# A change to a kernel

A Trainium2 kernel in Tile for eight cores. Each change is traced through the code before it is run; then its result is given, and at the end why.

## The inputs

From the reference program:

~~~python
D_MODEL = 1024
BATCH = 1
SEQ = 512
DEPTH = 2
GRID_W = 64
CTX_LEN = 256
N_MIXERS = 3
N_MOD = 9
D_FF = 2816
MACARON_W = 0.5
NORM_EPS = 1e-6
NEG_INF = -1e9
DA_HEADS = 8
DA_HEAD_DIM = 64
DA_Q_BLOCK = 128
ROPE_BASE = 10000.0
ROPE_PAIRS = DA_HEAD_DIM // 4
NA_HEADS = 16
NA_HEAD_DIM = D_MODEL // NA_HEADS
NA_ROWS = 8
NA_COLS = 16
RW_HEAD = 64
RW_HEADS = D_MODEL // RW_HEAD
RW_DECAY_LORA = 64
RW_AAA_LORA = 64
RW_GATE_LORA = 160
RW_LN_EPS = 64e-5
kernel_name = 'hybrid_diffattn_natten_rwkv7_dit'
_drawn_inputs = setup_float32
def setup_float32(seed: int = 0) -> dict:
    key = jax.random.key(0)
    ks = iter(jax.random.split(key, 48))
    f32 = jnp.float32
    D, F = D_MODEL, D_FF
    n_a, n_b, n_c = [len(range(m, DEPTH, N_MIXERS)) for m in range(N_MIXERS)]
    def nrm(shape, scale):
        return jax.random.normal(next(ks), shape, f32) * scale
    def gain(shape):
        return 1.0 + nrm(shape, 0.05)
    return {
        'x': nrm((BATCH, SEQ, D), 1.0),
        'c': nrm((BATCH, D), 1.0),
        'ctx': nrm((BATCH, CTX_LEN, D), 1.0),
        'c_ctx': nrm((D,), 1.0),
        'ada_w': nrm((DEPTH, D, N_MOD * D), 0.5 * D ** -0.5),
        'ada_b': nrm((DEPTH, N_MOD * D), 0.02),
        'norm_g': gain((DEPTH, 6, D)),
        'ffn_w_in': nrm((DEPTH, 2, D, 2 * F), D ** -0.5),
        'ffn_w_out': nrm((DEPTH, 2, F, D), F ** -0.5),
        'da_w_in': nrm((n_a, D, 3 * D), D ** -0.5),
        'da_w_out': nrm((n_a, D, D), D ** -0.5),
        'da_lambda': nrm((n_a, 4, DA_HEAD_DIM), 0.1),
        'da_subln_g': gain((n_a, 2 * DA_HEAD_DIM)),
        'na_w_in': nrm((n_b, D, 3 * D), D ** -0.5),
        'na_w_out': nrm((n_b, D, D), D ** -0.5),
        'na_rpb': nrm((n_b, NA_HEADS, 2 * NA_ROWS - 1, 2 * NA_COLS - 1), 0.2),
        'rw_mu': jax.random.uniform(next(ks), (n_c, 6, D), f32),
        'rw_w_in': nrm((n_c, D, 3 * D), D ** -0.5),
        'rw_w_out': nrm((n_c, D, D), D ** -0.5),
        'rw_w0': jax.random.uniform(next(ks), (n_c, 2, D), f32, -6.0, -1.0),
        'rw_w1': nrm((n_c, 2, D, RW_DECAY_LORA), D ** -0.5),
        'rw_w2': nrm((n_c, 2, RW_DECAY_LORA, D), 0.1 * RW_DECAY_LORA ** -0.5),
        'rw_a0': nrm((n_c, 2, D), 0.1),
        'rw_a1': nrm((n_c, 2, D, RW_AAA_LORA), D ** -0.5),
        'rw_a2': nrm((n_c, 2, RW_AAA_LORA, D), RW_AAA_LORA ** -0.5),
        'rw_g1': nrm((n_c, D, RW_GATE_LORA), D ** -0.5),
        'rw_g2': nrm((n_c, RW_GATE_LORA, D), RW_GATE_LORA ** -0.5),
        'rw_k_k': 0.85 + nrm((n_c, D), 0.05),
        'rw_k_a': gain((n_c, D)),
        'rw_r_k': nrm((n_c, RW_HEADS, RW_HEAD), 0.1),
        'rw_ln_g': gain((n_c, D)),
        'rw_ln_b': nrm((n_c, D), 0.02),
    }
def setup_float32(seed=0):
    import zlib
    import numpy as np
    out = dict(_drawn_inputs(seed))
    spreads = {}
    factors = {'da_subln_g': 3.453, 'na_rpb': 5.283}
    for name, (base, spread) in spreads.items():
        noise = np.random.default_rng([zlib.crc32(name.encode()), seed]).standard_normal(out[name].shape)
        drawn = base * np.exp(spread * noise) if base else spread * noise
        out[name] = __import__('jax').numpy.asarray(drawn.astype(out[name].dtype))
    for name, factor in factors.items():
        out[name] = (out[name] * factor).astype(out[name].dtype)
    return out
def setup_inputs():
    return {k: jnp.asarray(v).astype(jnp.bfloat16) for k, v in setup_float32(0).items()}
~~~

## The kernel

This version passes the check below. Parts that the changes do not touch are left out, as marked.

~~~python
import math
import numpy as np
import ml_dtypes
import concourse.bass as bass
from concourse import mybir
FP = mybir.dt.float32
BF = mybir.dt.bfloat16
ACT = mybir.ActivationFunctionType
ALU = mybir.AluOpType
AX = mybir.AxisListType
GROUPS = [list(range(8))]
EPS = 1e-6
FSH = 352
FCH = [(0, 128), (128, 128), (256, 96)]
LAM_INIT = 0.8 - 0.6 * math.exp(0.0)
WIN0 = [0, 8, 24, 32]
def input_shard_spec():
    ax = ("core_a", "core_b", "hbm")
    return {"x": (None, ax, None), "ctx": (None, ax, None)}
def _bf(a):
    return np.ascontiguousarray(a.astype(np.float32)).astype(ml_dtypes.bfloat16)
def _rope_tables():
    t = np.arange(512)
    pos = np.stack([t // 64, t % 64], axis=0).astype(np.float32)
    freq = (10000.0 ** (-np.arange(16, dtype=np.float32) / 16)).astype(np.float32)
    cos = np.zeros((128, 512), np.float32)
    sin = np.zeros((128, 512), np.float32)
    for p in range(128):
        axis, pair = (p % 64) // 32, p % 16
        ang = pos[axis] * freq[pair]
        cos[p], sin[p] = np.cos(ang), np.sin(ang)
    return cos, sin
def _perm():
    m = np.zeros((128, 128), np.float32)
    for d in range(128):
        if (d % 32) < 16:
            m[d + 16, d] = -1.0
        else:
            m[d - 16, d] = 1.0
    return m
def _window_onehot():
    w = np.zeros((32, 64, 32), np.float32)
    for c in range(64):
        start = min(max(c - 8, 0), 48)
        for k in range(32):
            kc = WIN0[c // 16] + k
            if start <= kc < start + 16:
                w[kc - c + 15, c, k] = 1.0
            else:
                w[31, c, k] = -1e9
    return w.reshape(32, 2048)
class Kern:
    def __init__(self, tc, ins, outs):
        self.tc, self.nc, self.ins, self.out = tc, tc.nc, ins, outs[0]
    def exchange(self, out, in_, stream, **pat):
        with self.tc.collective(replica_groups=GROUPS, shared_outs=[out], sems=1, stream=stream) as cc:
            inc = cc.remote_dma_broadcast_einops(out, in_, remote_sem=cc.sems[0], **pat)
            cc.wait_inc(cc.sems[0], inc, acquire=[out])
    def plan_loads(self):
        self.flight, self.window, self.limit, self.per = [], False, 620000, 1
        self.todo, self.have, self.gate, self.slots, self.tag_of, self.stop = [], {}, None, {}, {}, ("ada", "s", 0)
        self.plan_ada("p", 0, 0, 384)
        self.plan_win(0, 0)
        self.plan_wout(0, 0)
        self.plan_ada("q", 0, 3072, 384)
        self.plan_qkv("da", 0)
        self.plan_ada("s", 0, 6144, 384)
        self.plan_wo("da", 0)
        self.plan_win(0, 1)
        self.plan_wout(0, 1)
        self.plan_ada("r", 1, 0, 1152)
        self.plan_win(1, 0)
        self.plan_wout(1, 0)
        self.plan_qkv("na", 1)
        self.plan_wo("na", 1)
        self.plan_win(1, 1)
        self.plan_wout(1, 1)
    def plan(self, key, shape, tag, bufs, pieces):
        self.slots.setdefault(tag, bufs)
        def first():
            self.slots[tag] -= 1
            self.tag_of[key] = tag
            self.have[key] = self.wp.tile(shape, BF, name=tag, tag=tag, bufs=bufs)
        for i, f in enumerate(pieces):
            self.todo.append((key, tag, first if i == 0 else None, f))
    def after_gate(self, d):
        if self.gate is not None:
            self.tc.add_manual_dep(d.ins, self.gate.ins.name, mybir.DependencyInfo(mybir.DependencyClass.Sync, mybir.DependencyReason.DATA), reason="paced load")
    def pop(self, i=0):
        key, tag, first, f = self.todo.pop(i)
        if first:
            first()
        o, src = f(self.have[key])
        d = self.nc.sync.dma_start(out=o, in_=src)
        self.after_gate(d)
        size = math.prod(o.shape)
        if self.window:
            left = self.limit - size
            for f, n in reversed(self.flight):
                left -= n
                if left < 0:
                    self.tc.add_manual_dep(d.ins, f.ins.name, mybir.DependencyInfo(mybir.DependencyClass.Sync, mybir.DependencyReason.DATA), reason="loads in flight")
                    break
        self.flight.append((d, size))
    def tick(self, inst, n=1):
        n *= self.per
        self.gate = inst
        for _ in range(n):
            seen = set()
            for i, (key, tag, first, f) in enumerate(self.todo):
                if key == self.stop:
                    return
                if key not in seen and (first is None or (self.slots[tag] > 0 and tag not in seen)):
                    self.pop(i)
                    break
                seen |= {key, tag}
            else:
                return
    def done(self, *keys):
        for k in keys:
            self.slots[self.tag_of[k]] += 1
    def need(self, *keys):
        while True:
            i = next((i for i, t in enumerate(self.todo) if t[0] in keys), None)
            if i is None:
                break
            self.pop(i)
        r = [self.have[k] for k in keys]
        return r if len(r) > 1 else r[0]
    def plan_win(self, l, i):
        src = self.ins["ffn_w_in"][l, i].rearrange("(k p) f -> p k f", p=128)
        pc = []
        d = 4 - 2 * l
        for k in range(0, 8, d):
            for s in range(2):
                pc.append(lambda t, s=s, k=k: (t[:, k : k + d, s, :], src[:, k : k + d, bass.ds(self.pid * FSH + s * 2816, FSH)]))
        self.plan(("win", l, i), [128, 8, 2, FSH], "win", 2, pc)
    def plan_wout(self, l, i):
        src = self.ins["ffn_w_out"][l, i].rearrange("(r j) d -> j r d", j=FSH)
        for c, (o, n) in enumerate(FCH):
            k = 2 - l
            self.plan(("wout", l, i, c), [128, 8, 1024], "wout", 5, [
                lambda t, h=h, o=o, n=n: (t[0:n, h : h + k, :], src[o : o + n, h : h + k, :]) for h in range(0, 8, k)])
    def plan_qkv(self, name, l):
        src = self.ins[name + "_w_in"][0].rearrange("(k p) f -> p k f", p=128)
        self.plan(("wqkv", l), [128, 8, 3, 128], "wqkv", 1, [
            lambda t, s=s: (t[:, :, s, :], src[:, :, bass.ds(self.pid * 128 + s * 1024, 128)]) for s in range(3)])
    def plan_wo(self, name, l):
        srco = self.ins[name + "_w_out"][0].rearrange("(r p) d -> p r d", p=128)
        k = 2 - l
        self.plan(("wo", l), [128, 8, 1024], "wout", 5, [
            lambda t, h=h: (t[:, h : h + k, :], srco[:, h : h + k, :]) for h in range(0, 8, k)])
    def plan_ada(self, tag, l, off, per):
        src = self.ins["ada_w"][l].rearrange("(k p) f -> p k f", p=128)
        for j in range(0, per, 384):
            self.plan(("ada", tag, j // 384), [128, 8, 384], "ada", 3, [
                lambda t, j=j, k=k: (t[:, k : k + 4, :], src[:, k : k + 4, bass.ds(self.pid * per + off + j, 384)]) for k in (0, 4)])
    def ada_part(self, nw, tag, j, bias, M, between=None):
        nc = self.nc
        w = self.need(("ada", tag, j))
        n = 3 * nw
        ps = self.ps.tile([128, 16, 2], FP, name="adaps", tag="st")
        for i in range(3):
            for k in range(8):
                o = 128 * i
                nc.tensor.matmul(ps[:, i, :], w[:, k, o : o + 128], self.cT[:, k, :], start=(k == 0), stop=(k == 7))
        if j == 0:
            self.mine = self.cp.tile([128, n, 2], FP, name="adam" + tag)
        mine = self.mine
        with self.tc.high_priority():
            mi = nc.vector.tensor_copy(mine[:, 3 * j : 3 * j + 3, :], ps[:, 0:3, :])
        self.done(("ada", tag, j))
        if j < nw - 1:
            return
        every = self.cp.tile([128, 8, n, 2], FP, name="adae" + tag)
        self.exchange(every[:], mine[:], "m", repeat="R p n t -> S p R n t")
        if between:
            between(mi)
        with self.tc.high_priority():
            nc.vector.tensor_tensor(
                out=M, in0=every[:].rearrange("p r n t -> p (r n) t"),
                in1=bias.unsqueeze(2).to_broadcast([128, 8 * n, 2]), op=ALU.add)
    def derive(self, l, s, coef):
        nc, M, g = self.nc, self.M[l], self.gT
        A = self.cp.tile([128, 8, 2], FP, name=f"A{l}{s}")
        G = self.cp.tile([128, 8, 2], FP, name=f"G{l}{s}")
        m = lambda j: M[:, 8 * j : 8 * j + 8, :]
        gb = lambda j: g[:, 6 * l + j, :].unsqueeze(2).to_broadcast([128, 8, 2])
        nc.vector.scalar_tensor_tensor(out=A[:], in0=m(3 * s + 1), scalar=1.0, in1=gb(2 * s), op0=ALU.add, op1=ALU.mult)
        nc.vector.scalar_tensor_tensor(out=G[:], in0=m(3 * s + 2), scalar=coef, in1=gb(2 * s + 1), op0=ALU.mult, op1=ALU.mult)
        return A, m(3 * s), G
    def rsqrt(self, out, ms, scale, tag):
        n = ms.shape[-1]
        l = self.sp.tile([128, n], FP, name="lnm", tag="lnm" + tag)
        self.nc.scalar.activation(out=l[:], in_=ms, func=ACT.Ln, scale=scale, bias=self.eps[:])
        return self.nc.scalar.activation(out=out, in_=l[:], func=ACT.Exp, scale=-0.5)
    def rstd(self, sq, n, tag, ss=None):
        nc = self.nc
        if ss is None:
            ss = self.ps.tile([128, 512], FP, name="ss", tag="st")[:]
        for k in range(8):
            nc.tensor.matmul(ss[:, 0:n], self.ones1024[:], sq[:, k, :], start=(k == 0), stop=(k == 7))
        r = self.sp.tile([128, n], BF, name="rstd", tag="rstd" + tag)
        self.rsqrt(r[:], ss[:, 0:n], 1.0, tag)
        return r[:].unsqueeze(1).to_broadcast([128, 4, n])
    def bc(self, v, t, n):
        return v[:, :, t : t + 1].to_broadcast([128, v.shape[1], n])
    def square(self, st, src):
        sq = self.sp.tile([128, 8, st["n"]], BF, name="sq", tag="sq" + st["name"], bufs=1)
        self.nc.scalar.activation(out=sq[:, 0:4, :], in_=src[:, 0:4, :], func=ACT.Square)
        self.nc.scalar.activation(out=sq[:, 4:8, :], in_=src[:, 4:8, :], func=ACT.Square)
        return sq
    def start(self, st, s, late=False, ss=None):
# ... lines 214 to 218 left out
        with self.tc.high_priority():
            sq = self.square(st, h)
            ha = h
            eng = st.get("eng") or nc.vector
            if not late:
                ha = self.sp.tile([128, 8, n], BF, name="ha", tag="ha" + nm)
                eng.tensor_tensor(out=ha[:], in0=h[:], in1=self.bc(self.mods[s][0], t, n), op=ALU.mult)
            rb = self.rstd(sq, n, nm, ss)
            u = self.sp.tile([128, 8, n], BF, name="u", tag="u" + nm, bufs=1)
            st["ug"] = []
            step = 8 // nx
            for i in range(nx):
                for k in range(i * step, i * step + step, 4):
                    q = slice(k, k + 4)
                    prev = ui if k else None
                    ui = eng.tensor_tensor(out=u[:, q, :], in0=ha[:, q, :], in1=rb, op=ALU.mult)
                    if prev is not None:
                        self.order(prev, ui)
                    if not late:
                        ui = eng.tensor_tensor(out=u[:, q, :], in0=u[:, q, :], in1=st["B"][s][:, q, :], op=ALU.add)
                if nm == "c":
                    if i == 0:
                        both = self.xp.tile([128, nx, 8, step, n], BF, name="ug", tag="ugc")
                    ug = both[:, i]
                else:
                    ug = self.xp.tile([128, 8, step, n], BF, name="ug", tag=f"ug{nm}{i}")[:]
                self.exchange(ug, u[:, i * step : i * step + step, :], "m" if nm == "c" and i else nm + str(i), repeat="R p k f -> S p R k f")
                st["ug"].append(ug)
        st["u_i"] = ui
    def modulate(self, st, s, after=None, lo=0, hi=8):
        A, B, _ = self.mods[s]
        t = st["t"]
        with self.tc.high_priority():
            for k in range(lo, hi):
                v = self.ug(st, k)
                i = self.nc.vector.tensor_scalar(out=v, in0=v, scalar1=A[:, k, t : t + 1], scalar2=B[:, k, t : t + 1], op0=ALU.mult, op1=ALU.add)
                if after is not None:
                    self.order(after, i)
                after = i
        return i
    def ug(self, st, k):
        step = 8 // len(st["ug"])
        return st["ug"][k // step][:, :, k % step, :]
    def post(self, st, y, G, out=None, after=None):
        nc, h, n, t = self.nc, st["h"], st["n"], st["t"]
        nm = st["name"]
        with self.tc.high_priority():
            sq = self.square(st, y)
            yg = self.sp.tile([128, 8, n], BF, name="yg", tag="ha" + nm)
# ... lines 268 to 271 left out
            o = h if out is None else out
            eng = st.get("eng") or nc.vector
            for k in (0, 4):
                q = slice(k, k + 4)
                i = eng.tensor_tensor(out=yg[:, q, :], in0=yg[:, q, :], in1=rb, op=ALU.mult)
                if k:
                    self.order(ai, i)
                ai = eng.tensor_tensor(out=o[:, q, :], in0=h[:, q, :], in1=yg[:, q, :], op=ALU.add)
    def prep(self, s, sts):
        with self.tc.high_priority():
            self.mods[s] = self.derive(s[0], s[1], 1.0 if s[1] == 1 else 0.5)
            for st in sts:
                n, t, nm = st["n"], st["t"], st["name"]
                bx = self.sp.tile([128, 8, n], BF, name="Bx", tag="Bx" + nm)
                self.nc.gpsimd.tensor_copy(bx[:], self.bc(self.mods[s][1], t, n))
                st["B"][s] = bx
    def mm1(self, st, w, lo=0, hi=3, hooks={}, ticks=(1,) * 6):
        nc, n, nm = self.nc, st["n"], st["name"]
        N = 8 * n
# ... lines 291 to 293 left out
        for c in range(lo, hi):
            o, m = FCH[c]
            pss = [self.half(), self.half()]
            split = c == 0 and (len(st["ug"]) == 2 or st["s"] == (0, 0))
            if split:
                for s in range(2):
                    for k in range(4):
                        nc.tensor.matmul(pss[s][0:m, 0:N], w[:, k, s, o : o + m], self.ug(st, k), start=(k == 0), stop=False)
            for s in range(2):
# ... lines 303 to 305 left out
                if s == 0:
                    e = self.sp.tile([128, N], FP, name="sg", tag="sg" + nm)
# ... lines 308 to 312 left out
                if s == 0:
                    self.tick(mm, ticks[2 * c])
                    if 2 * c in hooks:
                        hooks[2 * c]()
            with self.tc.high_priority():
                st["hm_i"] = nc.vector.tensor_tensor(
                    out=hm[c // 2][0:m, :, c % 2, :], in0=ps[0:m, 0:N].rearrange("p (r f) -> p r f", r=8),
                    in1=e[0:m, :].rearrange("p (r f) -> p r f", r=8), op=ALU.mult)
            if c:
# ... lines 322 to 324 left out
                else:
                    g = self.xp.tile([128, 8, 3 - c, n], BF, name="hg", tag=f"hg{nm}{c}")
                    out = g[:]
                self.exchange(out, hm[c // 2][:], nm + str(c - 1), rearrange="R p S c f -> S p R c f")
                st["hg"][c // 2] = g
            self.tick(mm, ticks[2 * c + 1])
            if 2 * c + 1 in hooks:
                hooks[2 * c + 1]()
    def mm2_last(self, st, wk, hg, done):
        nc = self.nc
        w = self.need(*[wk + (c,) for c in range(3)])
        for a in range(2):
            y = self.ps.tile([128, 4, 64], FP, name="y", tag="y")
# ... lines 338 to 347 left out
    def mm2(self, st, wk, lo=0, hi=24, hooks={}, ticks=(), last=None):
        nc, n = self.nc, st["n"]
        if lo == 0:
            st["y"] = self.ps.tile([128, 8, 64], FP, name="y", tag="y")
# ... lines 352 to 367 left out
    def half(self):
        return self.pb.tile([128, 512], FP, name="half", tag="half", bufs=4, offset=0)
    def big(self, dims=(2, 512)):
        return self.pb.tile([128, *dims], FP, name="big", tag="big", bufs=2, offset=0)
    def order(self, first, then):
        self.tc.add_manual_dep(then.ins, first.ins.name, mybir.DependencyInfo(mybir.DependencyClass.NoSync, mybir.DependencyReason.DATA), reason="order")
    def warm(self, n, ps=None):
        if ps is None:
            ps = self.half()
        elif isinstance(ps, str):
            ps = self.ps.tile([128, 512], FP, name="warm", tag=ps)
        for i in range(n):
            self.nc.tensor.matmul(ps[:].rearrange("p (a b) -> p a b", a=4), self.ones1024[:], self.ones1024[:].unsqueeze(1).to_broadcast([128, 4, 128]), start=True, stop=True)
    def new_y(self):
        return self.ps.tile([128, 8, 64], FP, name="y", tag="y")
    def proj_T(self, ps, w, s, st, ticks=0):
        for k in range(8):
            mm = self.nc.tensor.matmul(ps, w[:, k, s, :], self.ug(st, k), start=(k == 0), stop=(k == 7))
        self.tick(mm, ticks)
    def proj_part(self, ps, w, s, st, a):
        for k in range(a, a + 4):
            self.nc.tensor.matmul(ps[:], w[:, k, s, :], self.ug(st, k), start=(k == 0), stop=(k == 7))
    def proj_KQ(self, pk, pq, w, st, between=None, mid=None):
        for a in (0, 4):
            if a and mid:
                mid()
            for s, ps in ((1, pk), (0, pq)):
                for k in range(a, a + 4):
                    self.nc.tensor.matmul(ps[:], w[:, k, s, :], self.ug(st, k), start=(k == 0), stop=(k == 7))
                if between and a and s:
                    between()
    def proj_V(self, V, slot, w, st):
        nc, n = self.nc, st["n"]
        g = 128 // n
        nch = 8 // g
        ps = self.ps.tile([128, 4, 128], FP, name="vps", tag="y")
        for i in range(nch):
            for k in range(8):
                for q in range(g):
                    nc.tensor.matmul(ps[n * q : n * q + n, i, :], self.ug(st, k)[:, g * i + q, :], w[:, k, 2, :], start=(k == 0), stop=(k == 7))
        nc.scalar.copy(out=V[:, slot : slot + nch, :], in_=ps[:, 0:nch, :])
    def window_V(self, V, slot, w, st):
        nc = self.nc
        ps = self.ps.tile([128, 512], FP, name="vT", tag="y")
        self.proj_T(ps[:], w, 2, st)
        vw = self.ap.tile([128, 4, 8, 32], BF, name="vw", tag="vw")
        src = ps[:].rearrange("p (r c) -> p r c", r=8)
        def copies():
            for b in (0, 2):
                o = ps[:, WIN0[b] : WIN0[b] + 32]
                two = bass.AP(o.tensor, o.offset, [list(o.ap[0]), [8, 2], [64, 8], [1, 32]])
                (nc.vector.tensor_copy if b else nc.scalar.copy)(out=vw[:, b : b + 2], in_=two)
        def turn():
            pt = self.ps.tile([128, 8, 128], BF, name="vt", tag="st")
            flat = vw[:].rearrange("p b r c -> p (b r c)")
            for j in range(8):
                nc.tensor.transpose(pt[:, j, :], flat[:, 128 * j : 128 * j + 128], self.ident[:])
            self.order(self.last_max, nc.vector.tensor_copy(V[:, slot : slot + 8, :], pt[:]))
        return copies, turn
    def out_proj(self, st, og, wo, y):
        nc, n = self.nc, st["n"]
        for r in range(8):
            for d in range(8):
                nc.tensor.matmul(y[:, d, 0:n], wo[:, r, 128 * d : 128 * d + 128], og[:, r, :],
                                 start=(r == 0 and d == 0), stop=(r == 7 and d == 7))
        return y[:, :, 0:n]
    def rope(self, ps, scale, dst, between=None):
        nc = self.nc
        raw = self.sp.tile([128, 512], BF, name="raw", tag="raw")
# ... lines 437 to 441 left out
        t1 = self.sp.tile([128, 512], BF, name="t1", tag="t1", bufs=1)
        nc.vector.tensor_tensor(out=t1[:], in0=raw[:], in1=self.cos[:], op=ALU.mult)
        t2 = self.sp.tile([128, 512], BF, name="t2", tag="sgx")
        nc.vector.tensor_tensor(out=t2[:], in0=rot[:], in1=self.sin[:], op=ALU.mult)
        nc.vector.tensor_tensor(out=dst, in0=t1[:], in1=t2[:], op=ALU.add)
    def softmax(self, S, nk, j, nm, sm, max=True):
        nc = self.nc
# ... lines 449 to 457 left out
        p = self.sp.tile([128, 768], BF, name="p", tag=f"p{j}")
        nc.scalar.activation(out=p[:, 0:nk], in_=S, func=ACT.Exp, bias=nm[:, j : j + 1], scale=1.0, accum_out=sm[:, j : j + 1])
        return p
    def diag(self, sm, j, ident, after=None):
        nc = self.nc
        c = self.sp.tile([128, 1], FP, name="cs", tag=f"cs{j}")
        i = nc.vector.reciprocal(out=c[:], in_=sm[:, j : j + 1])
        if after is not None:
            self.order(after, i)
        d = self.sp.tile([128, 128], BF, name="dg", tag=f"dg{j}")
        i = nc.vector.tensor_scalar(out=d[:], in0=ident[:], scalar1=c[:], scalar2=None, op0=ALU.mult)
        self.diags[j] = i
        return d, i
    def flush(self):
        if self.pending:
            f, self.pending = self.pending, None
            f()
    def diag_pair(self, sm, idents):
        ds = [self.diag(sm, 0, idents[0]), None]
        def second():
            ds[1] = self.diag(sm, 1, idents[1], self.last_max)
        self.pending = second
        return ds
    def da_scores(self, qT, qo, kT, nk, ticks, mid=None):
        nc = self.nc
        ps_ = []
        sm = self.sp.tile([128, 2], FP, name="sm", tag="sm")
        nm = self.sp.tile([128, 2], FP, name="nmax", tag="nmax")
        if nk <= 256:
            S = self.big()
# ... lines 488 to 492 left out
        else:
            for j in range(2):
                S = self.big((1024,))
# ... lines 496 to 500 left out
                for a in range(0, nk, 512):
                    b = min(a + 512, nk)
                    mm = nc.tensor.matmul(S[:, a:b], qT[lo, qo : qo + 128], kT[lo, a:b], start=True, stop=True)
                ps_.append(self.softmax(S[:, 0:nk], nk, j, nm, sm))
                if j == 0:
                    self.flush()
# ... lines 507 to 510 left out
    def da_turn(self, pd, nch):
# ... lines 512 to 514 left out
        pts = self.sp.tile([128, 8, 128], BF, name="pts", tag="pts")
        for a in range(0, nch, 3):
            b = min(a + 3, nch)
            pt = self.ps.tile([128, 4, 128], FP, name="pt", tag="st")
# ... lines 519 to 526 left out
    def da_values(self, pts, V, nch, O, oo):
        nc = self.nc
        for c in range(nch):
            nc.tensor.matmul(O[:, oo : oo + 128], pts[:, c, :], V[:, c, :], start=(c == 0), stop=(c == nch - 1))
    def pipeline(self, scores, n, turn, values, hooks={}, between=()):
        self.diags, self.last_max, self.pending = [None, None], None, None
        pcs = [scores(0)]
        for f in between[:1]:
            f()
        pcs.append(scores(1))
        for f in between[1:]:
            f()
        for t in range(n):
            pts = turn(pcs[t])
            if t + 2 < n:
                pcs.append(scores(t + 2))
            if t in hooks:
                hooks[t]()
            values(t, pts)
    def da_norm(self, st, Os):
        nc, n, nm = self.nc, st["n"], st["name"]
        nt = 8 * n // 128
        ob = self.sp.tile([128, nt, 128], BF, name="obn", tag="obn" + nm, bufs=1)
        for i, O in enumerate(Os):
            ss = self.sp.tile([128, 2], FP, name="oss", tag="oss")
            for t in range(2):
                sq = self.sp.tile([128, 128], BF, name="osq", tag="osq")
                nc.scalar.activation(out=sq[:], in_=O[:, 128 * t : 128 * t + 128], func=ACT.Square, accum_out=ss[:, t : t + 1])
            r = self.sp.tile([128, 2], FP, name="orstd", tag="orstd")
            self.rsqrt(r[:], ss[:], 1.0 / 128, "o")
            for t in range(2):
                nc.vector.tensor_scalar(out=ob[:, 2 * i + t, :], in0=O[:, 128 * t : 128 * t + 128], scalar1=r[:, t : t + 1], scalar2=None, op0=ALU.mult)
        return ob
    def da_send(self, st, ob):
        nc, n, nm = self.nc, st["n"], st["name"]
        nt = 8 * n // 128
        pt = self.ps.tile([128, 4, 128], BF, name="opt", tag="st")
        for t in range(nt):
            nc.tensor.transpose(pt[:, t, :], ob[:, t, :], self.ident[:])
        om = self.sp.tile([128, 8, n], BF, name="om", tag="om" + nm, bufs=1)
        nc.vector.tensor_scalar(out=om[:].rearrange("p r f -> p (r f)"), in0=pt[:, 0:nt, :].rearrange("p t q -> p (t q)"), scalar1=self.subg[:], scalar2=None, op0=ALU.mult)
        return self.gather_o(st, om, "1" if nm == "x" else "0")
    def gather_o(self, st, om, stream="0"):
        n, nm = st["n"], st["name"]
        og = self.xp.tile([128, 8, n], BF, name="og", tag="og" + nm)
        self.exchange(og[:], om[:], nm + stream, rearrange="R p S f -> S p R f")
        return og
    def diff_attention(self, sc, sx, s, bT):
        nc = self.nc
        G = self.mods[s][2]
        nxt = (0, 2)
        w = self.need(("wqkv", 0))
        kT = self.ap.tile([128, 768], BF, name="kT", tag="kT")
        qTc = self.ap.tile([128, 256], BF, name="qTc", tag="qTc")
        qTx = self.ap.tile([128, 512], BF, name="qTx", tag="qTx")
        V = self.ap.tile([128, 10, 128], BF, name="V", tag="V")
# ... lines 583 to 591 left out
        def ada_s():
            self.ada_part(1, "s", 0, bT[:, 0, 48:72], self.M[0][:, 48:72, :])
            self.prep(nxt, [sc, sx])
            self.warm(4, wt)
        Oc = [self.ps.tile([128, 512], FP, name="O", tag="y")]
        wt = self.ps.tile([128, 512], FP, name="warm", tag="y")
        kq, og = [], []
        def values_c(t, p):
            kq.append(self.half())
            self.proj_part(kq[t], w, 1 - t, sx, 0)
            self.da_values(p, V, 2, Oc[0], 128 * t)
# ... lines 603 to 606 left out
        self.proj_part(pq, w, 0, sx, 4)
        og.append(self.da_send(sc, obc))
        ogc = og[0]
        self.rope(pk[:], 1.0, kT[:, 256:768])
# ... lines 611 to 613 left out
        wo = self.need(("wo", 0))
        sc["eng"] = nc.gpsimd
        def out_c():
            ys.append(self.new_y())
            ys.append(self.out_proj(sc, ogc, wo, ys[0]))
            self.warm(2, "st")
        def start_c():
            self.start(sc, nxt, ss=ys[0][:].rearrange("p a b -> p (a b)"))
        def post_c():
            self.post(sc, ys[1], G, after=self.first_max)
            self.warm(2, "st")
        Ox, ys = [], []
        self.stop = ("win", 1, 0)
        def start_x():
            self.start(sx, nxt)
            self.stop, self.limit = None, 400000
            self.tick(sx["u_i"], 8)
            self.per = 2
        def values(t, p):
            if t % 2 == 0:
                Ox.append(self.ps.tile([128, 512], FP, name="O", tag="y"))
            self.da_values(p, V, 6, Ox[-1], 128 * (t % 2))
        self.pipeline(lambda t: self.da_scores(qTx, 128 * t, kT, 768, (6, 6, 6, 6)[t], start_c if t == 3 else None), 4, lambda pd: self.da_turn(pd, 6), values,
                      between=(out_c, post_c))
        sc["eng"] = None
        w_in = self.need(("win", 0, 1))
        obx = self.da_norm(sx, Ox)
        og = []
        self.mm1(sc, w_in, 0, 2, {2: lambda: og.append(self.da_send(sx, obx))})
        self.mm1(sc, w_in, 2, 3)
        yx = self.out_proj(sx, og[0], wo, self.new_y())
# ... lines 645 to 648 left out
    def na_scores(self, b, qT, kT):
# ... lines 650 to 652 left out
        S = [self.half(), self.half()]
# ... lines 654 to 661 left out
        nm = self.sp.tile([128, 2], FP, name="nmax", tag="nmax")
        sm = self.sp.tile([128, 2], FP, name="sm", tag="sm")
        p = [self.softmax(S[0][:], 512, 0, nm, sm)]
        self.flush()
        p.append(self.softmax(S[1][:], 512, 1, nm, sm))
        return p, self.diag_pair(sm, (self.ident, self.ident))
    def na_turn(self, pd, b):
# ... lines 669 to 671 left out
        pts = self.sp.tile([128, 8, 128], BF, name="pts", tag="pts")
        for h in range(2):
            if h and b % 2 == 0:
                self.warm(2, "y")
            pt = self.ps.tile([128, 4, 128], FP, name="pt", tag="st")
# ... lines 677 to 683 left out
    def na_values(self, b, pts, V, O):
        nc = self.nc
        for c in range(4):
            slot = c if c < 2 else 2 * b + c
            for h in range(2):
                lo = slice(64 * h, 64 * h + 64)
                nc.tensor.matmul(O[lo, 128 * (b % 2) : 128 * (b % 2) + 128], V[:, slot, 64 * h : 64 * h + 64], pts[:, 4 * h + c, :], start=(c == 0), stop=(c == 3))
    def na_attention(self, sc, sx, s, halves):
        nc = self.nc
        w = self.need(("wqkv", 1))
        kT = self.ap.tile([128, 768], BF, name="kT", tag="kT")
        qT = self.ap.tile([128, 4, 8, 16], BF, name="qT", tag="qTx")
        V = self.ap.tile([128, 10, 128], BF, name="V", tag="V")
# ... lines 697 to 708 left out
        G = self.mods[s][2]
        wo = self.need(("wo", 1))
        og, ys, Os = [], [], []
        def send(i):
            om = self.sp.tile([128, 8, 32], BF, name="om", tag="om" + halves[i]["name"], bufs=1)
            with self.tc.high_priority():
                nc.vector.tensor_copy(om[:].rearrange("p r (b c) -> p b r c", b=2), Os[i][:, 0:256].rearrange("p (b r c) -> p b r c", b=2, r=8))
            og.append(self.gather_o(halves[i], om))
        for b in range(4):
            pts = self.na_turn(pcs[b], b)
            if b < 2:
                pcs.append(self.na_scores(b + 2, qT, kT))
            if b == 0:
                self.proj_V(V, 0, w, sc)
                self.done(("wqkv", 1))
                vturn()
            if b % 2 == 0:
                Os.append(self.ps.tile([128, 512], FP, name="O", tag="y"))
# ... lines 727 to 731 left out
            if b == 2:
                ys.append(self.out_proj(halves[0], og[0], wo, self.new_y()))
        self.warm(4)
        self.start(halves[0], (1, 2))
        ys.append(self.out_proj(halves[1], og[1], wo, self.new_y()))
        self.done(("wo", 1))
        self.warm(2)
        self.post(halves[1], ys[1], G)
        self.warm(3)
    def na_loads(self):
        nc, pid = self.nc, self.pid
        rp = self.cp.tile([32, 32], BF, name="rp")
        nc.vector.memset(rp[:], 1.0)
        self.after_gate(nc.sync.dma_start(out=rp[0:30, 0:31], in_=self.ins["na_rpb"][0].rearrange("h a b -> (h a) b")[bass.ds(pid * 30, 30), :]))
        oh = self.wp.tile([32, 2048], BF, name="oh", tag="ada", bufs=3)
        nc.sync.dma_start(out=oh[:], in_=nc.inline_tensor(_bf(_window_onehot()), name="window_onehot")[:])
        return rp, oh
    def na_bias_table(self, rp, oh):
        nc = self.nc
        pt = self.ps.tile([32, 32], BF, name="rpt", tag="st")
        nc.tensor.transpose(pt[:], rp[:], self.ident[0:32, 0:32])
        rpT = self.cp.tile([32, 32], BF, name="rpT")
        nc.vector.tensor_copy(rpT[:], pt[:])
        return rpT, oh
    def na_bias(self, rpT, oh):
        nc = self.nc
        tt = self.wp.tile([32, 2048], BF, name="tt", tag="ada", bufs=3)
# ... lines 759 to 763 left out
        T = self.dp.tile([2, 64, 15, 32], BF, name="T")
        for h in range(2):
            nc.sync.dma_start(out=T[h].rearrange("c a k -> a c k"), in_=tt[15 * h : 15 * h + 15, :].rearrange("a (c k) -> a c k", c=64))
        self.bias = self.cp.tile([128, 4, 2, 256], BF, name="bias")
        for r in range(8):
            for h in range(2):
                nc.sync.dma_start(
                    out=self.bias[16 * r : 16 * r + 16, :, h, :],
                    in_=T[h].rearrange("(b c) a k -> c b (a k)", b=4)[:, :, 32 * (7 - r) : 32 * (15 - r)])
    def da_consts(self):
        nc, ins, cp = self.nc, self.ins, self.cp
        self.perm = cp.tile([128, 128], BF, name="perm")
        self.after_gate(nc.sync.dma_start(out=self.perm[:], in_=nc.inline_tensor(_bf(_perm()), name="rope_perm")[:]))
        cos, sin = _rope_tables()
        self.cos = cp.tile([128, 512], BF, name="cos")
        self.after_gate(nc.sync.dma_start(out=self.cos[:], in_=nc.inline_tensor(_bf(cos), name="rope_cos")[:]))
        self.sin = cp.tile([128, 512], BF, name="sin")
        self.after_gate(nc.sync.dma_start(out=self.sin[:], in_=nc.inline_tensor(_bf(sin), name="rope_sin")[:]))
        lv = cp.tile([128, 4, 64], BF, name="lv")
        self.after_gate(nc.sync.dma_start(out=lv[:], in_=ins["da_lambda"][0].partition_broadcast(128)))
        sg = cp.tile([128, 1], BF, name="sg")
        self.after_gate(nc.sync.dma_start(out=sg[:], in_=ins["da_subln_g"][0].rearrange("(p o) -> p o", o=1)))
        return lv, sg
    def da_lam(self, lv, sg):
        nc, cp = self.nc, self.cp
        self.subg = cp.tile([128, 1], FP, name="subg")
        nc.vector.tensor_scalar(out=self.subg[:], in0=sg[:], scalar1=1.0 - LAM_INIT, scalar2=None, op0=ALU.mult)
        lp = cp.tile([128, 2, 64], FP, name="lp")
        nc.vector.tensor_tensor(out=lp[:], in0=lv[:, 0:4:2, :], in1=lv[:, 1:4:2, :], op=ALU.mult)
        ls = cp.tile([128, 2], FP, name="ls")
        nc.vector.tensor_reduce(out=ls[:], in_=lp[:], axis=AX.X, op=ALU.add)
        le = cp.tile([128, 2], FP, name="le")
        nc.scalar.activation(out=le[:], in_=ls[:], func=ACT.Exp)
        lam = cp.tile([128, 1], FP, name="lam")
        nc.vector.scalar_tensor_tensor(out=lam[:], in0=le[:, 0:1], scalar=LAM_INIT, in1=le[:, 1:2], op0=ALU.add, op1=ALU.subtract)
        self.nident = cp.tile([128, 128], BF, name="nident")
        nc.vector.tensor_scalar(out=self.nident[:], in0=self.ident[:], scalar1=lam[:], scalar2=-1.0, op0=ALU.mult, op1=ALU.mult)
    def run(self):
        tc, nc, ins = self.tc, self.nc, self.ins
        MS = bass.MemoryType
        import contextlib
        with contextlib.ExitStack() as es:
            pool = lambda name, bufs, **k: es.enter_context(tc.tile_pool(name=name, bufs=bufs, **k))
            self.cp = pool("const", 1)
            self.wp = pool("w", 1)
            self.xp = pool("x", 1)
            self.sp = pool("s", 2)
            self.ap = pool("a", 1)
            self.ps = pool("ps", 2, space=MS.PSUM)
            self.pb = pool("pb", 2, space=MS.PSUM)
            self.dp = pool("d", 1, space=MS.DRAM)
            with tc.manual_schedule(engines={mybir.EngineType.PE}):
                self.body()
    def body(self):
        tc, nc, ins, cp = self.tc, self.nc, self.ins, self.cp
        self.pid = pid = nc.partition_id()
        nc.scalar.preload_act_table_set("natural_log_exp_and_others")
        self.ident = cp.tile([128, 128], BF, name="ident")
        nc.sync.dma_start(out=self.ident[:], in_=nc.inline_tensor(_bf(np.eye(128)), name="identity")[:])
        crow = cp.tile([16, 128], BF, name="crow")
        nc.sync.dma_start(out=crow[0:8, :], in_=ins["c"][0].rearrange("(k p) -> k p", p=128))
        nc.sync.dma_start(out=crow[8:16, :], in_=ins["c_ctx"].rearrange("(k p) -> k p", p=128))
        cr = self.wp.tile([32, 1024], BF, name="cr", tag="ada", bufs=3)
        nc.scalar.dma_start(out=cr[:], in_=ins["ctx"][0])
        xr = self.wp.tile([64, 1024], BF, name="xr", tag="ada", bufs=3)
        nc.scalar.dma_start(out=xr[:], in_=ins["x"][0])
        self.plan_loads()
        self.need(("ada", "p", 0))
        self.pop()
        self.pop()
        grow = cp.tile([96, 128], BF, name="grow")
        nc.scalar.dma_start(out=grow[:], in_=ins["norm_g"].rearrange("l j (k p) -> (l j k) p", p=128))
        brow = cp.tile([72, 2, 128], BF, name="brow")
        nc.scalar.dma_start(out=brow[:], in_=ins["ada_b"].rearrange("l (m p) -> m l p", p=128))
        self.ones1024 = cp.tile([128, 128], BF, name="ones1024")
        nc.vector.memset(self.ones1024[:], 1.0 / 1024)
        self.eps = cp.tile([128, 1], FP, name="eps")
        nc.vector.memset(self.eps[:], EPS)
        self.hm = {}
        for nm, n in (("c", 32), ("x", 64)):
            self.hm[nm] = []
            for i in range(2):
                t = cp.tile([128, 8, 2 - i, n], BF, name=f"hm{nm}{i}")
                if i:
                    nc.gpsimd.memset(t[96:128], 0.0)
                self.hm[nm].append(t)
        sc = {"name": "c", "n": 32, "t": 1, "s": None, "B": {}, "last": False}
        sx = {"name": "x", "n": 64, "t": 0, "s": None, "B": {}, "last": True}
        self.mods = {}
        def gains(mi):
# ... lines 854 to 857 left out
            self.gT = cp.tile([128, 12, 8], FP, name="gT")
            pt = self.ps.tile([128, 96], BF, name="gps", tag="st")
            nc.tensor.transpose(pt[:], grow[:], self.ident[0:96, 0:96])
            nc.vector.tensor_copy(self.gT[:].rearrange("p j k -> p (j k)"), pt[:])
            for l in range(2):
                pt = self.ps.tile([128, 72], BF, name="bps", tag="st")
                nc.tensor.transpose(pt[:], brow[:, l, :], self.ident[0:72, 0:72])
                nc.vector.tensor_copy(bT[:, l, :], pt[:])
        def rows(st, row):
            n = st["n"]
            pt = self.ps.tile([128, 8, 64], BF, name="hps", tag="st")
            for k in range(8):
                nc.tensor.transpose(pt[:, k, 0:n], row[:, 128 * k : 128 * k + 128], self.ident[0:n, 0:n])
            st["h"] = self.sp.tile([128, 8, n], FP, name="h", tag="h" + st["name"], bufs=1)
            nc.vector.tensor_copy(st["h"][:], pt[:, :, 0:n])
        rows(sc, cr)
        rows(sx, xr)
        crs = cp.tile([16, 128], BF, name="crs")
        ce = cp.tile([16, 128], FP, name="ce")
        nc.scalar.activation(out=ce[:], in_=crow[:], func=ACT.Exp, scale=-1.0)
        nc.scalar.activation(out=ce[:], in_=ce[:], func=ACT.Ln, bias=1.0)
        nc.scalar.activation(out=ce[:], in_=ce[:], func=ACT.Exp, scale=-1.0)
        nc.vector.tensor_tensor(out=crs[:], in0=ce[:], in1=crow[:], op=ALU.mult)
        pt = self.ps.tile([128, 16], BF, name="cps", tag="st")
        nc.tensor.transpose(pt[:], crs[:], self.ident[0:16, 0:16])
        self.cT = cp.tile([128, 8, 2], BF, name="cT")
        nc.vector.tensor_copy(self.cT[:].rearrange("p k t -> p t k"), pt[:].rearrange("p (t k) -> p t k", t=2))
        self.start(sc, (0, 0), late=True)
        self.warm(2)
        self.M = [cp.tile([128, 72, 2], FP, name=f"M{l}") for l in range(2)]
        bT = cp.tile([128, 2, 72], FP, name="bT")
        self.ada_part(1, "p", 0, bT[:, 0, 0:24], self.M[0][:, 0:24, :], gains)
        self.mods[(0, 0)] = self.derive(0, 0, 0.5)
        mi = self.modulate(sx, (0, 0), self.modulate(sc, (0, 0), sx["u_i"]), 0, 4)
        self.warm(5)
        s = (0, 0)
        w = self.need(("win", 0, 0))
        wk = ("wout", 0, 0)
        G = self.mods[s][2]
        self.mm1(sc, w, 0, 3, {1: lambda: self.modulate(sx, s, sc["hm_i"], 4, 8)}, ticks=(0, 1, 0, 1, 0, 1))
        self.mm1(sx, w)
        self.done(("win", 0, 0))
        def ada_q():
            self.ada_part(1, "q", 0, bT[:, 0, 24:48], self.M[0][:, 24:48, :])
            self.prep((0, 1), [sc, sx])
        def next_c():
            self.start(sc, (0, 1))
            self.stop = None
            self.gate = sc["u_i"]
            self.lam_in = self.da_consts()
            self.tick(sc["u_i"], 6)
        yc = self.mm2(sc, wk)
        yx = self.mm2(sx, wk, 0, 24, {3: lambda: self.post(sc, yc, G), 7: ada_q, 13: next_c})
        self.warm(2)
        self.post(sx, yx, G, after=sc["u_i"])
        self.warm(4)
        self.diff_attention(sc, sx, (0, 1), bT)
        s = (0, 2)
        def ada_r(j):
            self.ada_part(3, "r", j, bT[:, 1, :], self.M[1][:])
        na_in = []
        def loads():
            na_in.extend(self.na_loads())
            self.prep((1, 0), [sc, sx])
        ada_r(0)
        self.warm(2)
        ada_r(1)
        self.warm(2)
        w = self.need(("win", 0, 1))
        G = self.mods[s][2]
        self.mm1(sx, w, 0, 3, {0: lambda: self.post(sc, sc["y"][:, :, 0:32], G), 1: lambda: ada_r(2), 2: loads, 4: lambda: self.start(sc, (1, 0))}, ticks=(2, 2, 2, 1, 1, 1))
        self.done(("win", 0, 1))
        yx = self.mm2(sx, ("wout", 0, 1), ticks=(7, 11, 15, 19))
        s = (1, 0)
        w = self.need(("win", 1, 0))
        wk = ("wout", 1, 0)
        G1 = self.mods[s][2]
        self.mm1(sc, w, 0, 3, {0: lambda: self.post(sx, yx, G), 3: lambda: self.start(sx, (1, 0))}, ticks=(0,) * 6)
        self.prep((1, 1), [sc, sx])
        self.mm2(sc, wk, 0, 8, ticks=(7,), last=False)
        bias = []
        self.mm1(sx, w, 0, 3, {3: lambda: bias.extend(self.na_bias_table(*na_in))})
        self.done(("win", 1, 0))
        yx = self.mm2(sx, wk, 0, 8, ticks=(3,), last=False)
        self.done(wk + (0,))
        yx = self.mm2(sx, wk, 8, 24, {9: lambda: self.na_bias(*bias)}, ticks=(11, 15), last=False)
        yc = self.mm2(sc, wk, 8, 24, {11: lambda: self.post(sx, yx, G1), 22: lambda: self.start(sx, (1, 1))}, last=True)
        self.warm(2, "y")
        self.post(sc, yc, G1, after=sx["u_i"])
        self.warm(8, "y")
        self.prep((1, 2), [sx])
        s = (1, 2)
        joint = [self.xp.tile([128, 8, 2, 2 - i, 32], BF, name="hgj", tag=f"hgx{i + 1}") for i in range(2)]
        halves = []
        for i, nm in enumerate(("c", "x")):
            lo = slice(32 * i, 32 * i + 32)
            hm = [t[:].rearrange("p s c f -> p (s c f)")[:, 0 : 256 * (2 - j)].rearrange("p (s c f) -> p s c f", s=8, c=2 - j) for j, t in enumerate(self.hm[nm])]
            halves.append({"name": nm, "n": 32, "t": 0, "s": None, "last": True, "hm": hm, "joint": (joint, i),
                           "h": sx["h"][:, :, lo], "B": {s: sx["B"][s][:, :, lo]}})
        self.na_attention(sc, sx, (1, 1), halves)
        w = self.need(("win", 1, 1))
        self.mm1(halves[0], w, 0, 3, {0: lambda: self.start(halves[1], s)})
        hT = []
        def turn_h():
            hb = self.sp.tile([128, 8, 64], BF, name="hb", tag="raw")
            nc.vector.tensor_copy(hb[:], sx["h"][:])
            pt = self.ps.tile([64, 8, 128], BF, name="hTp", tag="st")
            for k in range(8):
                nc.tensor.transpose(pt[:, k, :], hb[:, k, :], self.ident[:])
            t = self.ap.tile([64, 1024], BF, name="hT", tag="vw")
            nc.scalar.copy(out=t[:], in_=pt[:].rearrange("p k f -> p (k f)"))
            hT.append(t)
        self.mm1(halves[1], w, 0, 3, {5: turn_h})
        G, hT = self.mods[s][2], hT[0]
        dst = self.out[0].rearrange("(r t) f -> t r f", r=8)
        ss = self.pb.tile([64, 512], FP, name="ss", tag="half", bufs=4, offset=0)
        ops, sqs, ygs = [], [], []
        def piece(i, y):
            with tc.high_priority():
                q = slice(4 * i, 4 * i + 4)
                sq = self.sp.tile([128, 4, 64], BF, name="sq", tag="sqx", bufs=1) if i == 0 else self.sp.tile([128, 4, 64], BF, name="sq2", tag="sqc", bufs=1)
                nc.scalar.activation(out=sq[:], in_=y, func=ACT.Square)
                yg = self.sp.tile([128, 4, 64], BF, name="yg", tag="hax")
                nc.vector.tensor_tensor(out=yg[:], in0=y, in1=self.bc(G[:, q, :], 0, 64), op=ALU.mult)
            sqs.append(sq)
            ygs.append(yg)
        def sums(i):
            for k in range(4):
                nc.tensor.matmul(ss[:, 0:1], sqs[i][:, k, :], self.ones1024[:, 0:1], start=(i == 0 and k == 0), stop=(i == 1 and k == 3))
        def turn(i):
            pt = self.ps.tile([64, 4, 128], BF, name="ops", tag="st")
            for k in range(4):
                nc.tensor.transpose(pt[:, k, :], ygs[i][:, k, :], self.ident[:])
            ops.append(pt)
        self.mm2_last(sx, ("wout", 1, 1), joint, {"y": piece, 16: lambda: (sums(0), turn(0))})
        sums(1)
        turn(1)
        with tc.high_priority():
            r = cp.tile([64, 1], FP, name="rT")
            l = cp.tile([64, 1], FP, name="lT")
            nc.scalar.activation(out=l[:], in_=ss[:, 0:1], func=ACT.Ln, bias=self.eps[0:64, :])
            nc.scalar.activation(out=r[:], in_=l[:], func=ACT.Exp, scale=-0.5)
            for i, eng in ((0, nc.sync), (1, nc.scalar)):
                q = slice(512 * i, 512 * i + 512)
                ob = self.sp.tile([64, 512], BF, name="ob", tag="pts")
                nc.vector.scalar_tensor_tensor(out=ob[:], in0=ops[i][:].rearrange("p k f -> p (k f)"), scalar=r[:], in1=hT[:, q], op0=ALU.mult, op1=ALU.add)
                oe = self.wp.tile([64, 8, 512], BF, name="oe", tag="win", bufs=2)
                self.exchange(oe[:], ob[:], f"x{i}", repeat="R p f -> S p R f")
                eng.dma_start(out=dst[:, :, q], in_=oe[:])
def kernel(tc, ins, outs):
    Kern(tc, ins, outs).run()
~~~

## The check

Each version is built for the chip and then run in the instruction-level simulator with its race detector on. The run must end, and the outputs must be finite and agree with the reference within bounds. A version can fail by a data race, a semaphore race, a deadlock, NaN or inf, wrong values, a read of memory that it has not written, or a refusal by the build. The simulator fills memory that was never written with NaN and refuses most reads of bytes that still belong to an earlier tile. Tile gives a tile its slot at its first write; tiles of one tag take their slots in the order in which the code first writes them, while other ready work may be reordered; a deadlock over slots is found when the kernel is built.

## Change 1, to the kernel above

~~~diff
--- before.py
+++ after.py
@@ -2,6 +2,7 @@
 import numpy as np
 import ml_dtypes
 import concourse.bass as bass
+from concourse.replica_groups import PhysicalAddress, get_dma_mask_from_physical, logical_to_physical_core_id
 from concourse import mybir
 FP = mybir.dt.float32
 BF = mybir.dt.bfloat16
@@ -56,6 +57,21 @@
         with self.tc.collective(replica_groups=GROUPS, shared_outs=[out], sems=1, stream=stream) as cc:
             inc = cc.remote_dma_broadcast_einops(out, in_, remote_sem=cc.sems[0], **pat)
             cc.wait_inc(cc.sems[0], inc, acquire=[out])
+    def gather_first(self, outs, ins, dst):
+        tc = self.tc
+        with tc.collective(replica_groups=GROUPS, shared_outs=[o[:] for o in outs], sems=len(outs), stream="x0") as cc:
+            for arm in tc.SwitchCoreId([mybir.EngineType.Pool, mybir.EngineType.SP], n=128):
+                rank = arm.logical % 8
+                chip = [logical_to_physical_core_id(arm.logical - rank + r, 0, trn_type="TRN2") for r in range(8)]
+                masks = [get_dma_mask_from_physical(p, chip[0]) for p in chip]
+                to = PhysicalAddress.from_phys(chip[0])
+                for o, i, sem in zip(outs, ins, cc.sems):
+                    cc.remote_dma(o[:, rank, :], i[:], remote_sem=sem, pid=to.pnc, routing_id=to.rid, dma_engine_mask=masks[rank])
+                if rank == 0:
+                    for o, sem in zip(outs, cc.sems):
+                        cc.wait_inc(sem, sum(bin(m).count("1") for m in masks), acquire=[o[:]])
+                    for k, o in enumerate(outs):
+                        self.nc.sync.dma_start(out=dst[:, :, 512 * k : 512 * k + 512], in_=o[:])
     def plan_loads(self):
         self.flight, self.window, self.limit, self.per = [], False, 620000, 1
         self.todo, self.have, self.gate, self.slots, self.tag_of, self.stop = [], {}, None, {}, {}, ("ada", "s", 0)
@@ -997,12 +1013,13 @@
             l = cp.tile([64, 1], FP, name="lT")
             nc.scalar.activation(out=l[:], in_=ss[:, 0:1], func=ACT.Ln, bias=self.eps[0:64, :])
             nc.scalar.activation(out=r[:], in_=l[:], func=ACT.Exp, scale=-0.5)
-            for i, eng in ((0, nc.sync), (1, nc.scalar)):
+            obs, oes = [], []
+            for i in range(2):
                 q = slice(512 * i, 512 * i + 512)
                 ob = self.sp.tile([64, 512], BF, name="ob", tag="pts")
                 nc.vector.scalar_tensor_tensor(out=ob[:], in0=ops[i][:].rearrange("p k f -> p (k f)"), scalar=r[:], in1=hT[:, q], op0=ALU.mult, op1=ALU.add)
-                oe = self.wp.tile([64, 8, 512], BF, name="oe", tag="win", bufs=2)
-                self.exchange(oe[:], ob[:], f"x{i}", repeat="R p f -> S p R f")
-                eng.dma_start(out=dst[:, :, q], in_=oe[:])
+                obs.append(ob)
+                oes.append(self.wp.tile([64, 8, 512], BF, name="oe", tag="win", bufs=2))
+            self.gather_first(oes, obs, dst)
 def kernel(tc, ins, outs):
     Kern(tc, ins, outs).run()
~~~

### Trace

**Step 1. Hunks.**
- Import: adds `PhysicalAddress`, `get_dma_mask_from_physical` and `logical_to_physical_core_id`.
- `gather_first`: one collective on stream "x0" with two semaphores, a switch over 128 core ids on Pool and SP, two `cc.remote_dma` per arm into `o[:, rank, :]`, and on rank 0 only two waits and two SP stores into `dst`.
- End of `body`: the loop makes two `ob` tiles (tag "pts", pool "s", 2 buffers) and two `oe` tiles (tag "win", 2 buffers). The two `exchange` calls ("x0", "x1") and the two stores on sync and scalar go, and one call of `gather_first` replaces them.

**Step 2. Imports and names.** `logical_to_physical_core_id`, `PhysicalAddress` and `get_dma_mask_from_physical` are called only in `gather_first`. `self.nc` and `self.tc` are set in `__init__`. `mybir.EngineType.Pool` and `.SP` use the enum that `run` already uses for `.PE`. `obs` and `oes` are filled before the call, and `dst` is defined before `piece`. `eng` leaves the loop header, and no line after it uses that name. The signatures of the imported helpers are not printed, so their argument order cannot be checked here.

**Step 3. Shapes.** `oe` is `[64, 8, 512]`, so `o[:, rank, :]` is `[64, 512]`; `ob` is `[64, 512]`, and both are BF.
- Rank 0 writes `o[:, 0, :]`, a middle rank 3 writes `o[:, 3, :]`, and rank 7 writes `o[:, 7, :]`: eight disjoint blocks of 1 KiB per partition, filling all 8 KiB.
- The old pattern `repeat="R p f -> S p R f"` likewise put sender R at index R of the middle dimension.
- `dst` is `(r t) f -> t r f` with r=8, so `dst[:, :, 0:512]` and `dst[:, :, 512:1024]` are `[64, 8, 512]`, matching `o[:]`. The two slices together cover all 1024 columns.

The layout agrees with the old one; no value moves to another row.

**Step 4. Are two `ob` tiles alive at once a slot problem?** Tag "pts" lives in pool "s" with the default of 2 buffers. The earlier "pts" tiles are read in `da_values` and `na_values` and have no printed reader near the end. The first `ob` takes one slot and the second the other. No third "pts" tile follows, so no first write waits for a release that comes later. On VectorE, `scalar_tensor_tensor` for i=0 and for i=1 are neighbours; each reads `r[:]`, written by ScalarE, and its own `ops[i]` in PSUM. It has one PSUM tensor and one SBUF tensor, which the Trainium skill's PSUM page allows (at most one tensor input from PSUM). These instructions are unchanged.

**Step 5. Slots of `oe`.** Tag "win" has two buffers of 8·2·352·2 = 11264 bytes; `oe` needs 8192, so it grows nothing. The order of "win" tiles is (0,0), (0,1), (1,0), (1,1), `oe` 0, `oe` 1. Could both `oe` tiles be needed while a weight still holds its slot? `oe` 0 follows (1,0), whose last reader is `self.mm1(sx, w, ...)` in layer 1, first FFN. `oe` 1 follows (1,1), whose last reader is `self.mm1(halves[1], w, 0, 3, {5: turn_h})`. Both precede `mm2_last`, which precedes the `ob` writes. Putting both outputs in one collective means it needs both slots at entry, and neither release depends on the collective. No cycle of slots appears.

**Step 6. May a peer write rank 0's `oe` before that slot is free there?** The destination is declared by `shared_outs=[o[:] for o in outs]` with `replica_groups=GROUPS`, the same declaration as in `exchange`. That declaration ties the peers' writes to the receiving side's release. Tile exempts a collective's ready signals from extra ordering precisely because the peers wait for them. All eight cores execute the `with` line, outside the switch, so each takes part. Every core also reaches it in the same program position, after `mm2_last`, `sums(1)` and `turn(1)`.

**Step 7. Semaphore count.** With per-engine increments, each mask bit is one DMA engine posting +1. The Trainium skill's DMA page describes completion that way: each participating engine's last descriptor posts a strongly ordered +1 after its data.
- Rank r sends with `masks[rank]`, computed as `get_dma_mask_from_physical(p, chip[0])` with p = `chip[r]`.
- Rank 0 waits for the sum of `bin(m).count("1")` over all eight masks on `cc.sems[0]`, and the same sum on `cc.sems[1]`.
- Trip rank 0 sends to itself with `masks[0]`, middle rank 3 with `masks[3]`, and rank 7 with `masks[7]`. Each is counted once per semaphore.

Does an intermediate count let the wait pass early? The threshold equals the whole total, so every sender's every engine must have posted. The two outputs have separate semaphores, so piece 1 cannot fill piece 0's count. This closes if `cc.remote_dma` increments by mask bits; the printed code does not show that method.

**Step 8. Ranks 1 to 7 never wait on `cc.sems`.** Is a semaphore left raised or waited on for ever? The address `to = PhysicalAddress.from_phys(chip[0])` is the same for all ranks of a chip, so only rank 0's semaphores rise, and only rank 0 has a wait. The counts and waits pair up. The source `ob` tiles are not rewritten after the call, so an unfinished send cannot meet a later write to them.

**Step 9. Arm arithmetic.** For logical 0, `arm.logical - rank + r` gives 0..7. For logical 67, rank 3 gives 64..71; for 127, rank 7 gives 120..127. `GROUPS` is one group, 0..7, and each chip has eight cores, so the first core of the chip is rank 0. The arm is chosen per core, and only one arm runs.

**Step 10. Store after wait.** Is `self.nc.sync.dma_start(out=dst..., in_=o[:])` ordered after arrival? `cc.wait_inc(..., acquire=[o[:]])` names the tile, and the store reads that same tile, so Tile has the dependency it has for a reader after `exchange`. The difference is that the store now stands inside the collective and the switch. The switch lists `Pool` and `SP`, and SP is the store's engine. Both waits come before both stores in the text. Whether the builder carries the dependency inside the block is not visible in the printed code. The stores are plain HWDGE copies from SBUF, legal for SP, and write disjoint columns.

**Step 11. Outputs on ranks 1 to 7.** The old code stored the whole output on every core; now only rank 0 stores. Does the check read the others' `outs[0]`? If it did, those bytes would be unwritten and would read as NaN. The printed code has only `input_shard_spec`, with no output counterpart, and every core formerly produced an identical full copy. Such a copy needs reading from only one core, and the rank chosen is the first. Nothing printed reads another core's copy, yet nothing printed excludes it either. This is the largest open risk.

**Step 12. Stream "x1" removed here.** The last use of "x1" is now an earlier exchange, whose wait is its own. No later line waits on the removed one. Stream "x0" keeps program order with its earlier users.

**Step 13. Weighing.** Shapes, slots, tags, arm arithmetic and counts agree, and no fault is certain on the printed lines. The riskiest new access is the SP read of `o[:]` inside the rank 0 arm, closed by `cc.wait_inc(sem, sum(...), acquire=[o[:]])` with the full total. The remaining doubts are the unwritten copies on ranks 1 to 7 (NaN, if they are compared) and unseen rules of the builder about the switch. The forecast is a pass, held with moderate confidence.

Verdict before the run: it passes the check (chance of passing: 57 in 100).

### Result

The version passed the check.

## Why change 1 passed

A near version read memory that it had not written, or went out of bounds:

~~~text
concourse.bass_interp.WorkerFailure: Worker process crashed during simulation: 2 (exit code 1), 3 (exit code 1), 4 (exit code 1), 7 (exit code 1), 8 (exit code 1)
Worker 2 raised RuntimeError: Attempt to read data for sbuf tensor oe_4417 (id: 390) accessed memory that's potentially conflicting with
- win_2094 (line 97, id: 223)
~~~

From that version to this one:

~~~diff
--- before.py
+++ after.py
@@ -58,8 +58,8 @@
             inc = cc.remote_dma_broadcast_einops(out, in_, remote_sem=cc.sems[0], **pat)
             cc.wait_inc(cc.sems[0], inc, acquire=[out])
-    def gather_first(self, outs, ins):
+    def gather_first(self, outs, ins, dst):
         tc = self.tc
         with tc.collective(replica_groups=GROUPS, shared_outs=[o[:] for o in outs], sems=len(outs), stream="x0") as cc:
-            for arm in tc.SwitchCoreId([mybir.EngineType.Pool], n=128):
+            for arm in tc.SwitchCoreId([mybir.EngineType.Pool, mybir.EngineType.SP], n=128):
                 rank = arm.logical % 8
                 chip = [logical_to_physical_core_id(arm.logical - rank + r, 0, trn_type="TRN2") for r in range(8)]
@@ -71,4 +71,6 @@
                     for o, sem in zip(outs, cc.sems):
                         cc.wait_inc(sem, sum(bin(m).count("1") for m in masks), acquire=[o[:]])
+                    for k, o in enumerate(outs):
+                        self.nc.sync.dma_start(out=dst[:, :, 512 * k : 512 * k + 512], in_=o[:])
     def plan_loads(self):
         self.flight, self.window, self.limit, self.per = [], False, 620000, 1
@@ -1019,7 +1021,5 @@
                 obs.append(ob)
                 oes.append(self.wp.tile([64, 8, 512], BF, name="oe", tag="win", bufs=2))
-            self.gather_first(oes, obs)
-            for i, eng in ((0, nc.sync), (1, nc.scalar)):
-                eng.dma_start(out=dst[:, :, 512 * i : 512 * i + 512], in_=oes[i][:])
+            self.gather_first(oes, obs, dst)
 def kernel(tc, ins, outs):
     Kern(tc, ins, outs).run()
~~~

The change sends every rank's half rows to the first core only. `to` is built from `chip[0]`, so `o[:, rank, :]` is filled on rank 0 alone; on ranks 1 to 7 no instruction writes `oe`. The easiest place to break is therefore any read of `oe` outside rank 0.

The near version had one: after `self.gather_first(oes, obs)` each core ran `eng.dma_start(out=dst[...], in_=oes[i][:])`. The message names that read: `oe_4417` on worker 2 conflicts with `win_2094`, an earlier tile of the shared tag "win". Nothing had been written over those bytes there. That workers 2, 3, 4, 7 and 8 are ranks without data, and worker 1 is rank 0, is likely; the message does not say so, nor why 5 and 6 are absent.

Here the stores stand under `if rank == 0:`, in an arm whose engine list now holds SP, so no other core reads `oe`.

On rank 0, `cc.wait_inc(..., acquire=[o[:]])` holds no engine; it declares the count, and the later stores wait because they read the acquired buffers. The threshold is the sum over all eight masks, with one semaphore per tile.

The rule that decides comes from the message: a tile nobody wrote on that core may not be read by a store.

The trace in hindsight. The forecast was right. Steps 10 and 11 decided it: the store reads the acquired tile, and only rank 0 stores. The trace never said outright that ranks 1 to 7 hold an `oe` with no writer, which is the hazard the near version met.

Step 6 is false in "Tile exempts a collective's ready signals from extra ordering": that exemption belongs to `tc.issue_after`, which the printed code does not use. Step 8 is false in "only rank 0's semaphores rise, and only rank 0 has a wait": where the arms of a switch announce different totals, the join pads the other arms up to the largest, so the semaphores of ranks 1 to 7 are raised there too, and the end of a Tile kernel waits for every announced count. Its conclusion that the counts and waits pair up still holds.

The pass settles three doubts for the simulator: the mask-bit count in step 7 is met, the dependency in step 10 is carried inside the arm, and the check does not fail on the unwritten outputs of ranks 1 to 7 in step 11. Step 7 rested on a guess about `cc.remote_dma`, step 6 on one about `shared_outs`. A chip was not run.

To carry over. When a broadcast to all cores becomes a gather to one, check that every read of the gathered tile moves into the arm of the core that receives it, and that this read names a buffer in `acquire=`.
